# A change to a kernel

A Trainium2 kernel in Tile. Each change is traced through the code before it is run; then its result is given, and at the end why.

## The inputs

From the reference program:

~~~python
D_MODEL = 2048
BATCH = 1
SEQ = 256
DEPTH = 1
N_META = 16
POOL_WINDOWS = (2, 4, 8, 16)
POOL_GROUP = 256
POOL_WIDTH = POOL_GROUP * len(POOL_WINDOWS)
MLA_HEADS = 16
Q_LORA = 512
KV_LORA = 512
QK_NOPE = 128
QK_ROPE = 64
V_DIM = 128
QK_DIM = QK_NOPE + QK_ROPE
MLA_WIDTH = MLA_HEADS * V_DIM
ROPE_THETA = 10000.0
SOFTMAX_SCALE = QK_DIM ** -0.5
D_FF = 5632
Q_BLOCK = 128
EPS = 1e-6
SPLITS = (POOL_WIDTH,
          POOL_WIDTH + Q_LORA,
          POOL_WIDTH + Q_LORA + KV_LORA,
          POOL_WIDTH + Q_LORA + KV_LORA + QK_ROPE,
          POOL_WIDTH + Q_LORA + KV_LORA + QK_ROPE + D_MODEL)
IN_COLS = POOL_WIDTH + Q_LORA + KV_LORA + QK_ROPE + 2 * D_MODEL
kernel_name = 'hybrid_pool_mla_macaron_block'
_drawn_inputs = setup_inputs
def setup_inputs(seed: int = 0) -> dict:
    key = jax.random.key(seed)
    ks = jax.random.split(key, 32)
    def dense(k, shape, fan_in):
        return jax.random.normal(k, shape, jnp.float32) * (fan_in ** -0.5)
    def gain(k, shape):
        return 1.0 + 0.1 * jax.random.normal(k, shape, jnp.float32)
    return {
        'x': jax.random.normal(ks[0], (BATCH, SEQ, D_MODEL), jnp.float32),
        'meta_tokens': jax.random.normal(ks[1], (N_META, D_MODEL), jnp.float32),
        'norm_ffn1_pre': gain(ks[2], (DEPTH, D_MODEL)),
        'norm_ffn1_post': gain(ks[3], (DEPTH, D_MODEL)),
        'ffn1_w_gu': dense(ks[4], (DEPTH, D_MODEL, 2 * D_FF), D_MODEL),
        'ffn1_w_down': dense(ks[5], (DEPTH, D_FF, D_MODEL), D_FF),
        'norm_mix_pre': gain(ks[6], (DEPTH, D_MODEL)),
        'norm_mix_post': gain(ks[7], (DEPTH, D_MODEL)),
        'w_in': dense(ks[8], (DEPTH, D_MODEL, IN_COLS), D_MODEL),
        'pool_w': dense(ks[9], (DEPTH, len(POOL_WINDOWS), POOL_GROUP, POOL_GROUP), POOL_GROUP),
        'pool_scale': gain(ks[10], (DEPTH, POOL_WIDTH)),
        'w_pool_o': dense(ks[11], (DEPTH, POOL_WIDTH, D_MODEL), POOL_WIDTH),
        'q_a_norm': gain(ks[12], (DEPTH, Q_LORA)),
        'w_q_b': dense(ks[13], (DEPTH, Q_LORA, MLA_HEADS * QK_DIM), Q_LORA),
        'kv_a_norm': gain(ks[14], (DEPTH, KV_LORA)),
        'w_kv_b': dense(ks[15], (DEPTH, KV_LORA, MLA_HEADS * (QK_NOPE + V_DIM)), KV_LORA),
        'w_mla_o': dense(ks[16], (DEPTH, MLA_WIDTH, D_MODEL), MLA_WIDTH),
        'w_out': dense(ks[17], (DEPTH, D_MODEL, D_MODEL), D_MODEL),
        'norm_ffn2_pre': gain(ks[18], (DEPTH, D_MODEL)),
        'norm_ffn2_post': gain(ks[19], (DEPTH, D_MODEL)),
        'ffn2_w_gu': dense(ks[20], (DEPTH, D_MODEL, 2 * D_FF), D_MODEL),
        'ffn2_w_down': dense(ks[21], (DEPTH, D_FF, D_MODEL), D_FF),
    }
def setup_inputs(seed=0):
    import zlib
    import numpy as np
    out = dict(_drawn_inputs(seed))
    spreads = {}
    factors = {'q_a_norm': 4.507, 'kv_a_norm': 3.482, 'pool_scale': 3.089}
    for name, (base, spread) in spreads.items():
        noise = np.random.default_rng([zlib.crc32(name.encode()), seed]).standard_normal(out[name].shape)
        drawn = base * np.exp(spread * noise) if base else spread * noise
        out[name] = __import__('jax').numpy.asarray(drawn.astype(out[name].dtype))
    for name, factor in factors.items():
        out[name] = (out[name] * factor).astype(out[name].dtype)
    return out
~~~

## The kernel

This version passes the check below.

~~~python
import math
from contextlib import ExitStack
import numpy as np
import concourse.bass as bass
import concourse.tile as tile
from concourse import mybir
F32 = mybir.dt.float32
F32R = mybir.dt.float32r
AF = mybir.ActivationFunctionType
ALU = mybir.AluOpType
P = 128
DM = 2048
NMETA = 16
L = 272
R = 256
KD = DM // P
DFF = 5632
KF = DFF // P
HEADS = 16
EPS = 1e-6
SCALE = 192.0 ** -0.5
WINDOWS = (2, 4, 8, 16)
CH, PT = 8, 4
RAW, HL = 5, 6
WARM = (3, 7)
GAP, SPACE = 4, 12
G_F1PRE, G_F1POST, G_MPRE, G_MPOST, G_F2PRE, G_F2POST = (16 * i for i in range(6))
G_PS, G_QA, G_KVA = 96, 104, 108
NG = 112
C_COS, C_SIN, C_MASK, C_KPE, C_FREE = 0, 272, 544, 960, 1232
SLOT = KD * L
class Nothing:
    def __getattr__(self, name):
        return self
    def __getitem__(self, key):
        return self
    def __call__(self, *args, **kwargs):
        return self
    def __enter__(self):
        return self
    def __exit__(self, *args):
        return False
class Weights:
    def __init__(self, nc, raw, parts, src, order, tick):
        self.nc, self.raw, self.parts, self.src, self.tick = nc, raw, parts, src, tick
        self.plan = order
        self.total = 0 if order is None else -(-len(order) // CH)
        self.order = []
        self.loaded, self.split = {}, {}
        self.n_loaded = self.n_split = 0
    def load(self, upto):
        while self.n_loaded < min(upto, self.total):
            c = self.n_loaded
            t = self.raw.tile([P, CH * P], F32, tag="raw", name=f"raw{c}")
            step = PT * P if c == 0 else CH * P
            for a in range(0, CH * P, step):
                self.nc.sync.dma_start(t[:, a : a + step], self.src[c, :, a : a + step])
            self.loaded[c] = t
            self.n_loaded += 1
    def divide(self, upto):
        nc = self.nc
        n = PT * P
        while self.n_split < min(upto, self.total * CH // PT):
            p = self.n_split
            c, half = divmod(p, CH // PT)
            t = self.loaded[c][:, half * n : (half + 1) * n]
            hi = self.parts.tile([P, n], F32R, tag="hi", name=f"hi{p}")
            lo = self.parts.tile([P, n], F32R, tag="lo", name=f"lo{p}")
            nc.scalar.activation(hi, t, AF.Copy)
            nc.vector.tensor_tensor(lo, t, hi.bitcast(F32), op=ALU.subtract)
            self.split[p] = (hi, lo)
            self.n_split += 1
    def take(self, *tiles):
        n = len(tiles)
        room = PT - len(self.order) % PT
        if room < n:
            self.order += [None] * room
        at = len(self.order)
        self.order += tiles
        if self.plan is None:
            return Nothing(), Nothing()
        assert self.plan[at : at + n] == list(tiles)
        p, j = divmod(at, PT)
        self.load((p + HL - 1) * PT // CH + RAW)
        self.divide(p + min(HL - 1, p // 2 + 2))
        for _ in tiles:
            self.tick()
        hi, lo = self.split[p]
        s = slice(j * P, (j + n) * P)
        return hi[:, s], lo[:, s]
class Later:
    def __init__(self):
        self.now, self.due = 0, []
    def __call__(self, *steps):
        at = self.now
        for delay, run in steps:
            at += delay
            self.due.append((at, run))
        self.due.sort(key=lambda d: d[0])
    def tick(self):
        self.now += 1
        while self.due and self.due[0][0] <= self.now:
            self.due.pop(0)[1]()
    def flush(self):
        while self.due:
            self.due.pop(0)[1]()
def build(nc, tc, ctx, hT, wsrc, gains_d, const_d, tables_d, out, order):
    mm = nc.tensor.matmul
    act = nc.scalar.activation
    dve = nc.vector
    pool_e = nc.gpsimd
    keep = ctx.enter_context(tc.tile_pool(name="keep", bufs=1))
    raw = ctx.enter_context(tc.tile_pool(name="raw", bufs=RAW))
    parts = ctx.enter_context(tc.tile_pool(name="parts", bufs=HL))
    big = ctx.enter_context(tc.tile_pool(name="big", bufs=9))
    tmp = ctx.enter_context(tc.tile_pool(name="tmp", bufs=6))
    psum = ctx.enter_context(tc.tile_pool(name="psum", bufs=8, space=bass.MemoryType.PSUM))
    later = Later()
    W = Weights(nc, raw, parts, wsrc, order, later.tick)
    def slot(cols, dt, name):
        t = big.tile([P, SLOT], dt, tag="S", name=name)
        return t[:, :cols]
    def slot3(n, m, dt, name):
        return slot(n * m, dt, name).rearrange("p (a b) -> p a b", a=n)
    def bank(name):
        return psum.tile([P, 512], F32, tag="ps", name=name)
    def temp(name):
        return tmp.tile([P, L], F32, tag="tmp", name=name)
    h = slot3(KD, L, F32, "h")
    gains = keep.tile([P, NG], F32, tag="gains", name="gains")
    const = keep.tile([P, 2 * P], F32, tag="const", name="const")
    nc.scalar.dma_start(gains, gains_d)
    zero = temp("zero")
    dve.memset(zero, 0.0)
    act(zero[:, P : P + 1], zero[:, :1], AF.Copy)
    for a, n, c in ((0, 1, 1), (1, 1, 2), (2, 2, 4), (4, 2, RAW)):
        nc.sync.dma_start(h[:, a : a + n, :], hT[:, a : a + n, :])
        W.load(c)
    pool_e.dma_start(const, const_d)
    ident, ones = const[:, :P], const[:, P:]
    eps = keep.tile([P, 2], F32, tag="eps", name="eps")
    pool_e.memset(eps[:, 0:1], EPS)
    pool_e.memset(eps[:, 1:2], 4 * EPS)
    acc = keep.tile([P, L], F32, tag="acc", name="acc")
    rs = keep.tile([P, L], F32, tag="rs", name="rs")
    small = keep.tile([P, 16], F32, tag="small", name="small")
    def gain(col, k):
        return gains[:, col + k : col + k + 1]
    class Two:
        def __init__(self, n, T, name, src=None):
            self.T, self.at = T, 16 * T
            self.s = [src or slot(self.at, F32R, f"{name}{i}") for i in range(-(-n // 8))]
            self.s = [a[:, : self.at].rearrange("p (a b c) -> p a b c", a=8, b=2) for a in self.s]
        def hi(self, k, t=None):
            return self.s[k // 8][:, k % 8, 0, self.T - (t or self.T) :]
        def lo(self, k, t=None):
            return self.s[k // 8][:, k % 8, 1, self.T - (t or self.T) :]
        def both(self, k, t):
            return self.s[k // 8][:, k % 8, :, self.T - t :]
    def mm3(o, w, x, first, last):
        (wh, wl), (xh, xl) = w, x
        mm(o, wh, xh, start=first, stop=False)
        mm(o, wh, xl, start=False, stop=False)
        mm(o, wl, xh, start=False, stop=last)
    def mm_wide(b, w, x, k, first, last):
        mm(b.rearrange("p (b c) -> p b c", b=2), w[0], x.both(k, R), start=first, stop=last,
           skip_group_check=True)
        mm(b[:, :R], w[1], x.hi(k, R), start=False, stop=last, skip_group_check=True)
    def join(b, s):
        act(s, b[:, R:], AF.Copy)
        return GAP, lambda: dve.tensor_tensor(s, b[:, :R], s, op=ALU.add)
    def warm(n, x=ident):
        b = bank("warm")
        for _ in range(n):
            mm(b[:, :P], x[:, :P], x[:, :P], start=True, stop=True)
    def rms_sums(sources, T, n, half=False):
        b = bank("rms")
        tt = (0, P, L - P)[: 3 if T == L else 2]
        m, c0 = len(tt), 400
        for i, s in enumerate(sources):
            for j, t0 in enumerate(tt):
                mm(b[:, c0 + j : c0 + j + 1], s[:, t0 : t0 + P], ones[:, :1],
                   start=i == 0 and j == 0, stop=i == len(sources) - 1, skip_group_check=True)
        sd = tmp.tile([P, 4], F32, tag="sd", name="sd", bufs=2)
        f = 4 if half else 1
        act(sd[:, :m], b[:, c0 : c0 + m], AF.Sqrt, scale=f / n, bias=eps[:, f // 4 : f // 4 + 1])
        dve.reciprocal(sd[:, :m], sd[:, :m])
        return b, sd
    def rms_spread(b, sd, T):
        for j, (t0, c) in enumerate(((0, 0), (P, 0), (L - P, P - NMETA))[: 3 if T == L else 2]):
            mm(b[:, t0 + c : t0 + P], sd[:, j : j + 1].to_broadcast([P, P]), ident[:, c:],
               start=True, stop=True)
    def rms(sources, T, n, half=False, wait=(0, 0)):
        b, sd = rms_sums(sources, T, n, half)
        warm(wait[0])
        rms_spread(b, sd, T)
        warm(wait[1])
        return b
    def squares(src, T, j, last=False):
        if j == 0:
            act(acc[:, :T], src, AF.Square)
            return []
        s = temp("sq")
        act(s[:, :T], src, AF.Square)
        if last:
            return [s]
        pool_e.tensor_tensor(acc[:, :T], acc[:, :T], s[:, :T], op=ALU.add)
        return []
    def load_table(func=AF.Sqrt):
        act(small[:, 15:16], eps[:, 0:1], func)
    class Stream:
        def __init__(self, T, g, update):
            self.T, self.g, self.update = T, g, update
            self.x = Two(KD, T, "x")
            self.last = []
        def step(self, s):
            k, T = s + 1, self.T
            todo = self.update(k + 1) if k + 1 < KD else ()
            if 0 <= k < KD:
                src, g, hi = h[:, k, L - T :], gain(self.g, k), self.x.hi(k)
                act(hi, src, AF.Copy, scale=g)
            for f in todo:
                f()
            if 0 <= k < KD:
                dve.scalar_tensor_tensor(self.x.lo(k), src, g, hi.bitcast(F32),
                                         op0=ALU.mult, op1=ALU.subtract)
                self.last = squares(src, T, k, k == KD - 1)
        def scale(self):
            b, sd = rms_sums([acc] + self.last, self.T, DM)
            def spread():
                rms_spread(b, sd, self.T)
                dve.tensor_copy(rs[:, : self.T], b[:, : self.T])
            return spread
    def products(names, n_k, x, T, wave, evac, stream=None, hooks={}, narrow=()):
        wide = [T == R and i not in narrow for i in range(len(names))]
        def part(i, k, b):
            t = T[i] if isinstance(T, list) else T
            w = W.take((names[i][0], k, names[i][1]))
            if wide[i]:
                mm_wide(b, w, x, k, k == 0, k == n_k - 1)
            else:
                mm3(b[:, :t], w, (x.hi(k, t), x.lo(k, t)), k == 0, k == n_k - 1)
        banks = [bank(f"w{i}") for i in range(wave)]
        if stream:
            stream.step(-2)
            stream.step(-1)
            W.divide(1)
        for k in range(n_k if wave else 0):
            if stream:
                stream.step(k)
                if k == n_k - 1:
                    spread = stream.scale()
            if k in hooks:
                hooks[k]()
            for i in range(wave):
                part(i, k, banks[i])
        if stream:
            spread()
        for i in range(wave):
            later((1 + SPACE * i, lambda i=i: evac(i, banks[i], wide[i])))
        for i in range(wave, len(names)):
            b = bank("m")
            for k in range(n_k):
                part(i, k, b)
            evac(i, b, wide[i])
    def post(names, n_k, x, T, g_post, half, wave, wait):
        t = slot3(KD, T, F32, "t")
        last = []
        def evac(j, b, wide):
            def rest():
                last.extend(squares(s, T, j, j == KD - 1))
                act(t[:, j, :], s, AF.Copy, scale=gain(g_post, j))
            if wide:
                s = temp("sum")[:, :R]
                later(join(b, s), (GAP, rest))
            else:
                s = b[:, :T]
                rest()
        products(names, n_k, x, T, wave, evac, narrow=(KD - 1,))
        later.flush()
        return t, rms([acc] + last, T, DM, half, wait)
    def advance(t, b, T, g_pre):
        def update(k):
            hk = h[:, k, L - T :]
            e = pool_e if k > 1 else dve
            return (lambda: dve.tensor_tensor(t[:, k, :], t[:, k, :], b[:, :T], op=ALU.mult),
                    lambda: e.tensor_tensor(hk, hk, t[:, k, :], op=ALU.add))
        return Stream(T, g_pre, update)
    def ffn(x, w_gu, w_down, g_post, wait):
        T = x.T
        a = Two(KF, T, "a")
        names = [(w_gu, j // 2 + (KF if j % 2 else 0)) for j in range(2 * KF)]
        gate = {}
        def evac(i, b, wide):
            j = i // 2
            u = temp("gu")[:, :T]
            scale = lambda src: dve.tensor_tensor(u, src, rs[:, :T], op=ALU.mult)
            if wide:
                first = (join(b, u), (0, lambda: scale(u)))
            else:
                scale(b[:, :T])
                first = ()
            if i % 2 == 0:
                gate[j] = u
                later(*first, (GAP, lambda: act(u, u, AF.Silu)))
                return
            hi, lo = a.hi(j), a.lo(j)
            later(*first, (GAP, lambda: dve.tensor_tensor(u, u, gate.pop(j), op=ALU.mult)),
                  (GAP, lambda: act(hi, u, AF.Copy)),
                  (GAP, lambda: dve.tensor_tensor(lo, u, hi.bitcast(F32), op=ALU.subtract)))
        products(names, KD, x.x, T, 6, evac, x)
        later.flush()
        load_table()
        return post([(w_down, j) for j in range(KD)], KF, a, T, g_post, True, 0, wait)
    warm(14, zero)
    def arrive(k):
        if k % 2 or not 2 <= k <= 10:
            return ()
        return (lambda: pool_e.dma_start(h[:, k + 4 : k + 6, :], hT[:, k + 4 : k + 6, :]),)
    t, b = ffn(Stream(L, G_F1PRE, arrive), "ffn1_w_gu", "ffn1_w_down", G_F1POST, WARM)
    x = advance(t, b, L, G_MPRE)
    MA = slot(SLOT, F32, "MA")
    pool_e.dma_start(MA[:, :C_KPE], tables_d)
    cos, sin, mask = MA[:, C_COS:C_SIN], MA[:, C_SIN:C_MASK], MA[:, C_MASK:C_KPE]
    kpe = MA[:, C_KPE:C_FREE]
    ckv = MA[:, C_FREE : C_FREE + 4 * L].rearrange("p (a b) -> p a b", a=4)
    cq = MA[:, C_FREE + 4 * L : C_FREE + 4 * L + 4 * R].rearrange("p (a b) -> p a b", a=4)
    kr = MA[:, C_FREE + 4 * L + 4 * R : C_FREE + 5 * L + 4 * R]
    CB = slot(8 * L + 8 * R, F32R, "CB")
    ckvh, ckvl = (CB[:, i * 4 * L : (i + 1) * 4 * L] for i in range(2))
    cq2 = CB[:, 8 * L : 8 * L + 8 * R].rearrange("p (a b c) -> p a b c", a=4, b=2)
    U = slot(10 * L, F32, "U")
    u = U[:, : 8 * L].rearrange("p (a b) -> p a b", a=8)
    win = [U[:, (8 + i) * L : (9 + i) * L] for i in range(2)]
    D = Two(8, R, "D")
    def rotate(o, src, s, T, lo):
        c = slice(L - T, L)
        r = temp("rot")
        def cross(q):
            a, z = 32 * q, 32 * (q ^ 1)
            dve.tensor_tensor(r[a : a + 32, :T], src[z : z + 32, :T], sin[z : z + 32, c], op=ALU.mult)
        later(*[(1, lambda q=q: cross(q)) for q in range(4)],
              (1, lambda: dve.tensor_tensor(o, src[:, :T], cos[:, c], op=ALU.mult)),
              (1, lambda: dve.tensor_tensor(o, o, r[:, :T], op=ALU.add)))
    def norm_small(src, T, g, hi, lo):
        st, last = {}, []
        def sums():
            st["b"], st["sd"] = rms_sums([acc] + last, T, 512)
        def scale(j):
            dve.tensor_tensor(src[:, j, :], src[:, j, :], st["b"][:, :T], op=ALU.mult)
        def high(j):
            act(hi(j), src[:, j, :], AF.Copy, scale=gain(g, j))
        def low(j):
            dve.scalar_tensor_tensor(lo(j), src[:, j, :], gain(g, j), hi(j).bitcast(F32),
                                     op0=ALU.mult, op1=ALU.subtract)
        later(*[(2 if j else 0, lambda j=j: last.extend(squares(src[:, j, :], T, j, j == 3))) for j in range(4)])
        later((14, sums), (6, lambda: rms_spread(st["b"], st["sd"], T)), (3, lambda: scale(0)))
        for j in range(4):
            if j:
                later((23 + j, lambda j=j: scale(j)))
            later((27 + 3 * j, lambda j=j: high(j)), (4, lambda j=j: low(j)))
    def windows(j):
        w = WINDOWS[j // 2]
        s = u[:, j, :]
        n, i = 1, 0
        while n < w:
            o = win[i]
            pool_e.tensor_tensor(o[:, 2 * n - 1 : L], s[:, 2 * n - 1 : L], s[:, n - 1 : L - n], op=ALU.add)
            s, n, i = o, 2 * n, 1 - i
        d = temp("d")
        def mean():
            dve.scalar_tensor_tensor(d[:, :R], s[:, NMETA:], 1.0 / w, u[:, j, NMETA:],
                                     op0=ALU.mult, op1=ALU.subtract)
        def high():
            act(D.hi(j), d[:, :R], AF.Copy)
        def low():
            dve.tensor_tensor(D.lo(j), d[:, :R], D.hi(j).bitcast(F32), op=ALU.subtract)
        later((9, mean), (2, high), (2, low))
    names = [("w_in", ("kv", j)) for j in range(4)] + [("w_in", ("kr", 0))]
    names += [("w_in", ("q", j)) for j in range(4)] + [("w_in", ("u", j)) for j in range(8)]
    width = [L] * 5 + [R] * 4 + [L] * 8
    def evac_in(i, b, wide):
        T = width[i]
        to = ([ckv[:, j, :] for j in range(4)] + [kr] + [cq[:, j, :] for j in range(4)]
              + [u[:, j, :] for j in range(8)])[i]
        dve.tensor_tensor(to, b[:, :T], rs[:, L - T :], op=ALU.mult)
        if i == 5:
            rotate(kpe, kr, 0, L, 0)
        if i == 10:
            norm_small(ckv, L, G_KVA, lambda j: ckvh[:, j * L : (j + 1) * L],
                       lambda j: ckvl[:, j * L : (j + 1) * L])
        if i == 12:
            norm_small(cq, R, G_QA, lambda j: cq2[:, j, 0, :], lambda j: cq2[:, j, 1, :])
        if i >= 9:
            windows(i - 9)
    products(names, KD, x.x, width, 6, evac_in, x)
    zp = slot3(KD, R, F32, "zp")
    zm = slot3(KD, R, F32, "zm")
    names = [("w_in", ("gp" if i < KD else "gm", i % KD)) for i in range(2 * KD)]
    Y = {}
    def evac_gate(i, b, wide):
        z = (zp if i < KD else zm)[:, i % KD, :]
        later(join(b, z), (0, lambda: dve.tensor_tensor(z, z, rs[:, NMETA:], op=ALU.mult)),
              (GAP, lambda: act(z, z, AF.Sigmoid)))
        if i == 8:
            Y["all"] = slot(SLOT, F32R, "Y")
            Y["y"] = Two(8, R, "y", Y["all"])
        if 8 <= i < 16:
            g, m = divmod(i - 8, 2)
            c = bank("pool")
            for k in range(2):
                mm3(c[:, :R], W.take(("pool_w", (g, k), m)), (D.hi(2 * g + k), D.lo(2 * g + k)), k == 0, k == 1)
            j, s = i - 8, gain(G_PS, i - 8)
            hi, lo = Y["y"].hi(j), Y["y"].lo(j)
            act(hi, c[:, :R], AF.Copy, scale=s)
            later((2, lambda: dve.scalar_tensor_tensor(lo, c[:, :R], s, hi.bitcast(F32),
                                                       op0=ALU.mult, op1=ALU.subtract)))
        if i == 17:
            rest = Y["all"][:, 16 * R :]
            pool_e.memset(rest.bitcast(F32), 0.0)
            for part, e in ((0, pool_e), (1, dve)):
                src = CB[:, 4 * L * part : 4 * L * (part + 1)].rearrange("p (a b) -> p a b", a=4)
                dst = rest[:, 64 + 16 * part : 64 + 16 * part + P].rearrange("p (a b) -> p a b", a=4)
                later((4, lambda e=e, dst=dst, src=src: e.tensor_copy(
                    dst[:, :, :NMETA], src[:, :, L - NMETA :].bitcast(F32))))
    products(names, KD, x.x, R, 0, evac_gate)
    later.flush()
    load_table(AF.Exp)
    yp, tail = Y["y"], Y["all"][:, 16 * R :]
    o2 = Two(HEADS, R, "o")
    QK = slot(SLOT, F32, "QK")
    at = [0]
    def ring(n, cols):
        r = []
        for _ in range(n):
            r.append(QK[:, at[0] : at[0] + cols])
            at[0] += cols
        assert at[0] <= SLOT
        return r
    q_r, k_r, qp_r, p_r, pt_r = ring(2, R), ring(2, L), ring(2, R), ring(2, 432), ring(2, 640)
    for pt in pt_r:
        pool_e.memset(pt[:, :P], 0.0)
    v_r = [MA[:, C_FREE + i * 1536 : C_FREE + (i + 1) * 1536].rearrange("p (a b) -> p a b", a=3)
           for i in range(2)]
    def proj_q(i):
        b = bank("q")
        for k in range(4):
            mm3(b[:, :R], W.take(("w_q_b", k, ("n", i))), (cq2[:, k, 0, :], cq2[:, k, 1, :]), k == 0, k == 3)
        act(q_r[i % 2], b[:, :R], AF.Copy)
    def proj_k(i):
        b = bank("k")
        for k in range(4):
            s = slice(k * L, (k + 1) * L)
            mm3(b[:, :L], W.take(("w_kv_b", k, ("k", i))), (ckvh[:, s], ckvl[:, s]), k == 0, k == 3)
        act(k_r[i % 2], b[:, :L], AF.Copy)
    def proj_qr(i):
        b = bank("qr")
        for k in range(4):
            mm3(b[:, :R], W.take(("w_q_b", k, ("r", i))), (cq2[:, k, 0, :], cq2[:, k, 1, :]), k == 0, k == 3)
        rotate(qp_r[i % 2], b, 0, R, 0)
    def proj_v(g):
        bs = [bank(f"v{i}") for i in range(3)]
        for k in range(4):
            wh, wl = W.take(*[("w_kv_b", k, ("v", 4 * g + j)) for j in range(4)])
            for part in range(2):
                h_, l_ = (CB[:, o : o + P] for o in (i * 4 * L + k * L + part * P for i in range(2)))
                mm(bs[part], h_, wh, start=k == 0, stop=False)
                mm(bs[part], h_, wl, start=False, stop=False)
                mm(bs[part], l_, wh, start=False, stop=k == 3)
            c = tail[:, 32 * k : 32 * k + P]
            mm(bs[2], c, wh, start=k == 0, stop=False)
            mm(bs[2], c, wl, start=False, stop=k == 3)
        for part in range(3):
            act(v_r[g % 2][:, part, :], bs[part], AF.Copy)
    def scores(i):
        b = bank("s")
        hp = 64 * (i % 2)
        q, k, qp = q_r[i % 2], k_r[i % 2], qp_r[(i // 2) % 2]
        for c, t0, n in ((0, 0, 144), (144, P, L)):
            mm(b[:, c : c + n], q[:, t0 : t0 + P], k[:, :n], start=True, stop=False)
            mm(b[:, c : c + n], qp[hp : hp + 64, t0 : t0 + P], kpe[hp : hp + 64, :n], start=False, stop=True)
        p = p_r[i % 2]
        st = tmp.tile([P, 6], F32, tag="st", name="st", bufs=2)
        blocks = list(enumerate(((0, 144), (144, L))))
        def greatest():
            for j, (c, n) in blocks:
                dve.tensor_tensor_reduce(p[:, c : c + n], b[:, c : c + n], mask[:, c : c + n], scale=1.0,
                                         scalar=-3.0e38, op0=ALU.add, op1=ALU.max, accum_out=st[:, j : j + 1])
            dve.tensor_scalar_mul(st[:, 2:4], st[:, 0:2], -SCALE)
        def exponents():
            for j, (c, n) in blocks:
                act(p[:, c : c + n], p[:, c : c + n], AF.Exp, scale=SCALE, bias=st[:, 2 + j : 3 + j],
                    accum_out=st[:, 4 + j : 5 + j])
        def shares():
            dve.reciprocal(st[:, 4:6], st[:, 4:6])
            dve.tensor_scalar_mul(p[:, 416:], p[:, 400:416], st[:, 5:6])
            for j, (c, n) in blocks:
                dve.tensor_scalar_mul(p[:, c : c + n], p[:, c : c + n], st[:, 4 + j : 5 + j])
        later((2, greatest), (3, exponents), (2, shares))
    def turn(i):
        b = bank("pt")
        p = p_r[i % 2]
        for c, a, n in ((P, 272, P), (2 * P, 0, P), (3 * P, 144, P), (0, 336, 96), (0, P, NMETA)):
            nc.tensor.transpose(b[:n, c : c + P], p[:, a : a + n], ident)
        pt = pt_r[i % 2]
        act(pt[:, P : 4 * P], b[:, P:], AF.Copy)
        dve.tensor_copy(pt[:NMETA, :P], b[:NMETA, :P])
        dve.tensor_copy(pt[64:96, 4 * P :], b[64:96, :P])
    def values(i):
        b = bank("o")
        v, pt = v_r[(i // 4) % 2], pt_r[i % 2]
        c = slice((i % 4) * P, (i % 4 + 1) * P)
        mm(b[:, :R], v[:, 0, c], pt[:, R : 2 * R], start=True, stop=False, skip_group_check=True)
        mm(b[:, :R], v[:, 1, c], pt[:, :R], start=False, stop=False, skip_group_check=True)
        mm(b[:, P:R], v[64:96, 2, c], pt[64:96, 4 * P :], start=False, stop=True, skip_group_check=True)
        hi, lo = o2.hi(i), o2.lo(i)
        act(hi, b[:, :R], AF.Copy)
        later((2, lambda: dve.tensor_tensor(lo, b[:, :R], hi.bitcast(F32), op=ALU.subtract)))
    def pool_out(m, ks, b):
        for k in ks:
            mm3(b[:, :R], W.take(("w_pool_o", k, m)), (yp.hi(k), yp.lo(k)), k == 0, k == 7)
        if ks[-1] == 7:
            dve.tensor_tensor(zp[:, m, :], b[:, :R], zp[:, m, :], op=ALU.mult)
    proj_qr(0)
    proj_q(0)
    proj_k(0)
    proj_v(0)
    for i in range(HEADS):
        scores(i)
        g = i // 4 + 1
        if i + 1 < HEADS:
            proj_q(i + 1)
            proj_k(i + 1)
        if i % 2 == 0 and i + 2 < HEADS:
            proj_qr(i // 2 + 1)
        if i % 4 == 1 and g < 4:
            proj_v(g)
        b = bank("po")
        pool_out(i, range(4), b)
        if i + 1 < HEADS:
            turn(i)
        pool_out(i, range(4, 8), b)
        if i + 1 < HEADS:
            values(i)
    y = Two(KD, R, "y")
    def evac_mla(m, b, wide):
        z, s = zm[:, m, :], temp("sum")[:, :R]
        def gated():
            dve.tensor_tensor(z, s, z, op=ALU.mult)
            pool_e.tensor_tensor(z, z, zp[:, m, :], op=ALU.add)
        later(join(b, s), (0, gated), (GAP + 3, lambda: act(y.hi(m), z, AF.Copy)),
              (GAP, lambda: dve.tensor_tensor(y.lo(m), z, y.hi(m).bitcast(F32), op=ALU.subtract)))
    last = HEADS - 1
    products([("w_mla_o", m) for m in range(KD)], HEADS, o2, R, 2, evac_mla,
             hooks={3: lambda: turn(last), 8: lambda: values(last)})
    later.flush()
    load_table()
    t, b = post([("w_out", m) for m in range(KD)], KD, y, R, G_MPOST, False, 6, WARM)
    t, b = ffn(advance(t, b, R, G_F2PRE), "ffn2_w_gu", "ffn2_w_down", G_F2POST, (0, 0))
    for a, n, e in ((0, 1, dve), (1, 1, dve), (3, 1, pool_e), (2, 1, dve), (4, 2, dve), (8, 1, pool_e), (6, 2, dve),
                    (9, 2, dve), (11, 1, pool_e), (12, 2, dve), (15, 1, pool_e), (14, 1, dve)):
        o, f = t[:, a : a + n, :], (b if e is dve else rs)[:, :R]
        if n > 1:
            f = f[:, None, :].to_broadcast([P, n, R])
        else:
            f = f[:, None, :]
        e.tensor_tensor(o, o, f, op=ALU.mult)
        e.tensor_tensor(o, o, h[:, a : a + n, NMETA:], op=ALU.add)
        nc.sync.dma_start(out[:, a : a + n, :], o)
        if a == 0:
            act(rs[:, :R], b[:, :R], AF.Copy)
    return W.order
def columns(name, m):
    a = np.arange(P)
    if name == "w_in":
        kind, j = m
        if kind == "kr":
            return 2048 + a % 64
        return {"u": 0, "q": 1024, "kv": 1536, "gp": 2112, "gm": 4160}[kind] + j * P + a
    if name == "w_q_b":
        kind, i = m
        if kind == "n":
            return i * 192 + a
        return (2 * i + a // 64) * 192 + P + a % 64
    if name == "w_kv_b":
        kind, i = m
        return i * 256 + (P if kind == "v" else 0) + a
    return m * P + a
def constants():
    f = np.float32
    pos = np.arange(L, dtype=f)
    inv = (f(10000.0) ** (-np.arange(0, 64, 2, dtype=f) / f(64))).astype(f)
    ang = (pos[:, None] * inv[None, :]).astype(f)
    cos, sin = np.cos(ang).T.astype(f), np.sin(ang).T.astype(f)
    mask = np.zeros((P, 416), f)
    q = np.arange(P)[:, None]
    mask[:, :144][np.arange(144)[None, :] > q + 16] = -1e30
    mask[:, 144:][np.arange(L)[None, :] > q + 144] = -1e30
    tables = np.concatenate([np.tile(cos, (4, 1)), np.tile(np.concatenate([sin, -sin]), (2, 1)), mask], 1)
    const = np.concatenate([np.eye(P, dtype=f), np.ones((P, P), f)], 1)
    return const, np.ascontiguousarray(tables)
def kernel(**inputs):
    import concourse.bacc as bacc
    from concourse.bass_utils import run_bass_kernel_spmd
    a = {k: np.asarray(v) for k, v in inputs.items()}
    dry = ExitStack()
    none = Nothing()
    order = build(none, none, dry, none, none, none, none, none, none, None)
    n = -(-len(order) // CH)
    w = np.zeros((n, P, CH, P), np.float32)
    for i, key in enumerate(order):
        if key is None:
            continue
        name, k, m = key
        src = a[name][0]
        if name == "pool_w":
            g, k = k
            src = src[g]
        c = columns(name, m)
        rows = src[k * P : (k + 1) * P]
        w[i // CH, :, i % CH, :] = rows[:, c[0] : c[0] + P] if c[-1] - c[0] == P - 1 and c[64] == c[0] + 64 else rows[:, c]
    hT = np.concatenate([a["meta_tokens"], a["x"][0]], 0).T.reshape(KD, P, L).transpose(1, 0, 2)
    gains = [a[k][0].reshape(-1, P).T for k in (
        "norm_ffn1_pre", "norm_ffn1_post", "norm_mix_pre", "norm_mix_post", "norm_ffn2_pre",
        "norm_ffn2_post", "pool_scale", "q_a_norm", "kv_a_norm")]
    const, tables = constants()
    arrays = {
        "hT": np.ascontiguousarray(hT), "w": w.reshape(n, P, CH * P),
        "gains": np.ascontiguousarray(np.concatenate(gains, 1)), "const": const, "tables": tables,
    }
    nc = bacc.Bacc("TRN2", target_bir_lowering=False, num_devices=1)
    args = [nc.dram_tensor(k, v.shape, F32, kind="ExternalInput").ap() for k, v in arrays.items()]
    out = nc.dram_tensor("out", (P, KD, R), F32, kind="ExternalOutput").ap()
    with tile.TileContext(nc) as tc, tc.manual_schedule(), ExitStack() as ctx:
        build(nc, tc, ctx, *args, out, order)
    r = run_bass_kernel_spmd(nc, [arrays], core_ids=[0])
    got = r.results[0]["out"]
    return np.ascontiguousarray(got.transpose(2, 1, 0)).reshape(1, R, DM)
~~~

## The check

Each version is built for the chip and then run in the instruction-level simulator with its race detector on. The run must end, and the outputs must be finite and agree with the reference within bounds. A version can fail by a data race, a semaphore race, a deadlock, NaN or inf, wrong values, a read of memory that it has not written, or a refusal by the build. The simulator fills memory that was never written with NaN and refuses most reads of bytes that still belong to an earlier tile. Tile gives a tile its slot at its first write; tiles of one tag take their slots in the order in which the code first writes them, while other ready work may be reordered; a deadlock over slots is found when the kernel is built. The race detector takes semaphore waits and drains, with what follows from them, as order. Queue order serves between TensorE's matmuls and transposes, except in the row-tile case below; on another engine it does not order a compute instruction's write after an earlier compute instruction's read, whatever the distance. It also counts as data races, when nothing orders them, two engines on one PSUM bank and 32-partition quadrant, reads included; two matmuls from different row tiles of one tiling mode into one bank and quadrant; and two Pool instructions in which different Q7 cores both read or both write the same 16 partitions, the cores being counted from each operand's start partition. A wait on an engine's compute instruction covers its earlier compute instructions. Most reads of SBUF or PSUM bytes last written under another tensor's name are refused, padding included.

## Change 1, to the kernel above

~~~diff
--- before.py
+++ after.py
@@ -129,14 +129,13 @@
     h = slot3(KD, L, F32, "h")
     gains = keep.tile([P, NG], F32, tag="gains", name="gains")
     const = keep.tile([P, 2 * P], F32, tag="const", name="const")
-    nc.scalar.dma_start(gains, gains_d)
+    nc.sync.dma_start(gains, gains_d)
     zero = temp("zero")
     dve.memset(zero, 0.0)
     act(zero[:, P : P + 1], zero[:, :1], AF.Copy)
-    for a, n, c in ((0, 1, 1), (1, 1, 2), (2, 2, 4), (4, 2, RAW)):
+    for a, n, c in ((0, 1, 1), (1, 1, 2), (2, 2, 4), (4, 4, RAW)):
         nc.sync.dma_start(h[:, a : a + n, :], hT[:, a : a + n, :])
         W.load(c)
-    pool_e.dma_start(const, const_d)
     ident, ones = const[:, :P], const[:, P:]
     eps = keep.tile([P, 2], F32, tag="eps", name="eps")
     pool_e.memset(eps[:, 0:1], EPS)
@@ -312,11 +311,12 @@
         later.flush()
         load_table()
         return post([(w_down, j) for j in range(KD)], KF, a, T, g_post, True, 0, wait)
-    warm(14, zero)
+    warm(10, zero)
     def arrive(k):
-        if k % 2 or not 2 <= k <= 10:
+        if k % 2 or not 4 <= k <= 10:
             return ()
-        return (lambda: pool_e.dma_start(h[:, k + 4 : k + 6, :], hT[:, k + 4 : k + 6, :]),)
+        return (lambda: nc.scalar.dma_start(const, const_d) if k == 4 else None,
+                lambda: pool_e.dma_start(h[:, k + 4 : k + 6, :], hT[:, k + 4 : k + 6, :]),)
     t, b = ffn(Stream(L, G_F1PRE, arrive), "ffn1_w_gu", "ffn1_w_down", G_F1POST, WARM)
     x = advance(t, b, L, G_MPRE)
     MA = slot(SLOT, F32, "MA")
@@ -333,15 +333,15 @@
     u = U[:, : 8 * L].rearrange("p (a b) -> p a b", a=8)
     win = [U[:, (8 + i) * L : (9 + i) * L] for i in range(2)]
     D = Two(8, R, "D")
-    def rotate(o, src, s, T, lo):
+    def rotate(o, src, T):
         c = slice(L - T, L)
         r = temp("rot")
         def cross(q):
             a, z = 32 * q, 32 * (q ^ 1)
-            dve.tensor_tensor(r[a : a + 32, :T], src[z : z + 32, :T], sin[z : z + 32, c], op=ALU.mult)
+            pool_e.tensor_tensor(r[a : a + 32, :T], src[z : z + 32, :T], sin[z : z + 32, c], op=ALU.mult)
         later(*[(1, lambda q=q: cross(q)) for q in range(4)],
-              (1, lambda: dve.tensor_tensor(o, src[:, :T], cos[:, c], op=ALU.mult)),
-              (1, lambda: dve.tensor_tensor(o, o, r[:, :T], op=ALU.add)))
+              (1, lambda: pool_e.tensor_tensor(o, src[:, :T], cos[:, c], op=ALU.mult)),
+              (1, lambda: pool_e.tensor_tensor(o, o, r[:, :T], op=ALU.add)))
     def norm_small(src, T, g, hi, lo):
         st, last = {}, []
         def sums():
@@ -385,7 +385,7 @@
               + [u[:, j, :] for j in range(8)])[i]
         dve.tensor_tensor(to, b[:, :T], rs[:, L - T :], op=ALU.mult)
         if i == 5:
-            rotate(kpe, kr, 0, L, 0)
+            rotate(kpe, kr, L)
         if i == 10:
             norm_small(ckv, L, G_KVA, lambda j: ckvh[:, j * L : (j + 1) * L],
                        lambda j: ckvl[:, j * L : (j + 1) * L])
@@ -394,7 +394,9 @@
         if i >= 9:
             windows(i - 9)
     products(names, KD, x.x, width, 6, evac_in, x)
-    zp = slot3(KD, R, F32, "zp")
+    zp_rest = slot(SLOT, F32, "zp")
+    zp = zp_rest[:, : KD * R].rearrange("p (a b) -> p a b", a=KD)
+    zp_rest = zp_rest[:, KD * R :]
     zm = slot3(KD, R, F32, "zm")
     names = [("w_in", ("gp" if i < KD else "gm", i % KD)) for i in range(2 * KD)]
     Y = {}
@@ -428,20 +430,22 @@
     load_table(AF.Exp)
     yp, tail = Y["y"], Y["all"][:, 16 * R :]
     o2 = Two(HEADS, R, "o")
-    QK = slot(SLOT, F32, "QK")
-    at = [0]
+    VP = slot(4096, F32R, "VP")
+    v_h, v_l = (VP[:, i * 1024 : (i + 1) * 1024].rearrange("p (a b) -> p a b", a=2) for i in range(2))
+    pt_r = [VP[:, 2048 + i * 1024 : 2048 + (i + 1) * 1024].rearrange("p (a b) -> p a b", a=2) for i in range(2)]
+    for pt in pt_r:
+        pool_e.memset(pt[:, :, :P].bitcast(F32), 0.0)
+    rest_r = [zp_rest[:, i * P : (i + 1) * P] for i in range(2)]
+    at = [C_FREE]
     def ring(n, cols):
         r = []
         for _ in range(n):
-            r.append(QK[:, at[0] : at[0] + cols])
+            r.append(MA[:, at[0] : at[0] + cols])
             at[0] += cols
         assert at[0] <= SLOT
         return r
-    q_r, k_r, qp_r, p_r, pt_r = ring(2, R), ring(2, L), ring(2, R), ring(2, 432), ring(2, 640)
-    for pt in pt_r:
-        pool_e.memset(pt[:, :P], 0.0)
-    v_r = [MA[:, C_FREE + i * 1536 : C_FREE + (i + 1) * 1536].rearrange("p (a b) -> p a b", a=3)
-           for i in range(2)]
+    q_r, k_r, qp_r, p_r = ring(2, R), ring(2, L), ring(2, R), ring(2, 432)
+    v_rest = ring(1, 512)[0]
     def proj_q(i):
         b = bank("q")
         for k in range(4):
@@ -457,7 +461,9 @@
         b = bank("qr")
         for k in range(4):
             mm3(b[:, :R], W.take(("w_q_b", k, ("r", i))), (cq2[:, k, 0, :], cq2[:, k, 1, :]), k == 0, k == 3)
-        rotate(qp_r[i % 2], b, 0, R, 0)
+        c = temp("qr")
+        act(c[:, :R], b[:, :R], AF.Copy)
+        rotate(qp_r[i % 2], c, R)
     def proj_v(g):
         bs = [bank(f"v{i}") for i in range(3)]
         for k in range(4):
@@ -470,8 +476,12 @@
             c = tail[:, 32 * k : 32 * k + P]
             mm(bs[2], c, wh, start=k == 0, stop=False)
             mm(bs[2], c, wl, start=False, stop=k == 3)
-        for part in range(3):
-            act(v_r[g % 2][:, part, :], bs[part], AF.Copy)
+        for part in range(2):
+            act(v_h[:, part, :], bs[part], AF.Copy)
+        act(v_rest, bs[2], AF.Copy)
+        for part in range(2):
+            later((1, lambda part=part: dve.tensor_tensor(
+                v_l[:, part, :], bs[part], v_h[:, part, :].bitcast(F32), op=ALU.subtract)))
     def scores(i):
         b = bank("s")
         hp = 64 * (i % 2)
@@ -503,16 +513,20 @@
         for c, a, n in ((P, 272, P), (2 * P, 0, P), (3 * P, 144, P), (0, 336, 96), (0, P, NMETA)):
             nc.tensor.transpose(b[:n, c : c + P], p[:, a : a + n], ident)
         pt = pt_r[i % 2]
-        act(pt[:, P : 4 * P], b[:, P:], AF.Copy)
-        dve.tensor_copy(pt[:NMETA, :P], b[:NMETA, :P])
-        dve.tensor_copy(pt[64:96, 4 * P :], b[64:96, :P])
+        act(pt[:, 0, P:], b[:, P:], AF.Copy)
+        act(pt[:NMETA, 0, :P], b[:NMETA, :P], AF.Copy)
+        later((2, lambda: dve.tensor_tensor(pt[:, 1, P:], b[:, P:], pt[:, 0, P:].bitcast(F32), op=ALU.subtract)),
+              (0, lambda: dve.tensor_tensor(pt[:NMETA, 1, :P], b[:NMETA, :P], pt[:NMETA, 0, :P].bitcast(F32),
+                                            op=ALU.subtract)),
+              (0, lambda: dve.tensor_copy(rest_r[i % 2][64:96, :], b[64:96, :P])))
     def values(i):
         b = bank("o")
-        v, pt = v_r[(i // 4) % 2], pt_r[i % 2]
+        pt, rest = pt_r[i % 2], rest_r[i % 2]
         c = slice((i % 4) * P, (i % 4 + 1) * P)
-        mm(b[:, :R], v[:, 0, c], pt[:, R : 2 * R], start=True, stop=False, skip_group_check=True)
-        mm(b[:, :R], v[:, 1, c], pt[:, :R], start=False, stop=False, skip_group_check=True)
-        mm(b[:, P:R], v[64:96, 2, c], pt[64:96, 4 * P :], start=False, stop=True, skip_group_check=True)
+        for part, s in ((0, slice(R, 2 * R)), (1, slice(0, R))):
+            mm3(b[:, :R], (v_h[:, part, c], v_l[:, part, c]), (pt[:, 0, s], pt[:, 1, s]), part == 0, part == 1)
+            if part == 0:
+                mm(b[:, P:R], v_rest[64:96, c], rest[64:96, :], start=False, stop=False, skip_group_check=True)
         hi, lo = o2.hi(i), o2.lo(i)
         act(hi, b[:, :R], AF.Copy)
         later((2, lambda: dve.tensor_tensor(lo, b[:, :R], hi.bitcast(F32), op=ALU.subtract)))
@@ -527,21 +541,20 @@
     proj_v(0)
     for i in range(HEADS):
         scores(i)
-        g = i // 4 + 1
+        if i:
+            values(i - 1)
         if i + 1 < HEADS:
             proj_q(i + 1)
             proj_k(i + 1)
         if i % 2 == 0 and i + 2 < HEADS:
             proj_qr(i // 2 + 1)
-        if i % 4 == 1 and g < 4:
-            proj_v(g)
+        if i and i % 4 == 0:
+            proj_v(i // 4)
         b = bank("po")
-        pool_out(i, range(4), b)
+        pool_out(i, range(6), b)
         if i + 1 < HEADS:
             turn(i)
-        pool_out(i, range(4, 8), b)
-        if i + 1 < HEADS:
-            values(i)
+        pool_out(i, range(6, 8), b)
     y = Two(KD, R, "y")
     def evac_mla(m, b, wide):
         z, s = zm[:, m, :], temp("sum")[:, :R]
~~~

### Trace

1. Hunks in order.
- Prologue: `gains` moves to the sync queue; h chunks 6 and 7 join the fourth load; the `const` DMA leaves.
- `warm(10, zero)` replaces 14. `arrive` starts at k = 4 and issues `const` on the scalar queue there.
- `rotate`: all six products and sums go from VectorE to GpSimd; the signature shrinks.
- `zp_rest`: the last 256 columns of the zp slot get a name.
- The `QK` slot becomes `VP` (4096 columns F32R: `v_h`, `v_l`, two `pt_r`). `rest_r` lies in `zp_rest`; the rings move to `MA` from column 1232, with `v_rest` after them.
- `proj_qr`: PSUM is copied to `temp("qr")` before `rotate`.
- `proj_v`: high and low parts, one buffer instead of two.
- `turn`: high and low parts of the transposed shares.
- `values`: mm3 over split parts plus one F32 product in the middle.
- Main loop: `values(i - 1)` after `scores(i)`, `proj_v(i // 4)` at i = 4, 8, 12, and pool_out cut 6 + 2.

2. Are all h chunks loaded before use? The first loop gives chunks 0, 1, 2-3 and 4-7. `arrive(k)` takes k = 4, 6, 8, 10 and loads 8-9, 10-11, 12-13, 14-15. `update(k + 1)` with k + 1 = 4 runs in step(2), while chunk 8 is read in step(7), where k = 8. All sixteen are covered.

3. Is `const` written before its first reader? The opening warm uses `zero`, and the squares use no constant. The first reader is `rms_sums` through `ones[:, :1]`, called by `stream.scale()` at k = 15. The DMA is issued in step(2), so it precedes that read in code order. `lambda: ... if k == 4 else None` parses as one lambda, and for the other k it returns None harmlessly. `warm(10, zero)` reads columns 0-127 of `zero`, which the memset filled.

4. Do the rings fit in MA? 2·256 + 2·272 + 2·256 + 2·432 = 2432, so from 1232 they end at 3664; `v_rest` ends at 4176, within 4352. The old tenants ckv, kr and cq have been consumed before `later.flush()`. They are the same tile, so writes are ordered by tracked dependencies. kpe at 960-1231 and the mask at 544-959 are not overlapped. VP uses 2048 + 2048 = 4096 columns of a slot of the same tag that QK had, so the slot count is unchanged.

5. Are the `pt` bytes written before `values`? For pt_r[0], the memset covers columns 0-127 of both halves. `act(pt[:, 0, P:], b[:, P:])` writes 128-511, and its PSUM source is filled by transposes at 128, 256 and 384. The low half is due 2 ticks after `turn(i)`; `pool_out(i, range(6, 8), b)` calls `take` twice, and the second tick fires it. `values(i)` comes in the next trip, so the write precedes the read in code. `rest_r[i % 2][64:96, :]` comes at the same due time; its source rows 64-95 of b are written by the (0, 336, 96) transpose. For the last head, hooks 3 and 8 are separated by 5·2 ticks. This closes.

6. Is `v` still the right group? At i = 4, `values(3)` runs before `proj_v(1)`, so group 0 is read in full before it is overwritten. `v_l` is due at ticks 1 and 2, with six pool_out ticks following. `values(4)` follows in trip 5. In `values`, key block 0 pairs with pt[256:512] and block 1 with pt[0:256], as before; the `rest` product hits columns P:R on partitions 64-95 between accumulations with `start=False`. Only the first matmul starts, so nothing is cleared. Its 32-row product lies between full-row products that also span its rows. Whether the detector takes it as a different row tile cannot be settled from the code, but the earlier version's 64:96 product sat in the same group too.

7. Operands of `rotate` on GpSimd: may they be PSUM? For kpe, src is `kr` in MA, SBUF. For heads, src is `c = temp("qr")`, filled by `act(c[:, :R], b[:, :R], AF.Copy)`. `cos` and `sin` are in MA. No GpSimd operand is in PSUM, so that rule of the Trainium skill's PSUM page is kept.

8. Which Q7 cores touch which partitions in `rotate`? Unroll `cross(q)` with a = 32q and z = 32(q^1), cores counted from each operand's start:
- cross(0): reads src 32-63 with cores 0 and 1, writes r 0-31.
- cross(1): reads src 0-31 with cores 0 and 1, writes r 32-63.
- cross(2): reads src 96-127 with cores 0 and 1, writes r 64-95.
- cross(3): reads src 64-95 with cores 0 and 1, writes r 96-127.
The next instruction, `pool_e.tensor_tensor(o, src[:, :T], cos[:, c], op=ALU.mult)`, starts at partition 0: core 2 reads src 32-47, core 3 reads 48-63, and core 6 reads 96-111. So src 32-47 is read by core 0 in cross(0) and by core 2 in the full product. The check counts two Pool instructions whose different cores both read the same 16 partitions, if nothing orders them.

9. Does anything order them? The full product writes `o`, which is kpe or qp_r, and reads src and cos. The crosses write r and read src and sin. They share src only as readers, so a tracker of RAW, WAR and WAW has no edge. The final sum reads r, so it waits for the crosses, but it comes after the full product. The Trainium skill's GPSIMD page says consecutive Pool instructions are no barrier between cores and that a semaphore wait is needed.

10. Could an indirect wait cover it? In the attention trips GpSimd holds only rotates. For qp_r[1], made by proj_qr(1) at i = 0, the full product has no earlier reader of o in this role. For qp_r[0] at i = 2, it waits for scores(0) and scores(1) on TensorE, which consumed the previous rotation and not this one's crosses. The wait on the ACT copy c is already met at cross(0), before any cross completed. One tick between them adds matmuls, which do not depend on the crosses. No line closes the pair; the 96-111 pair and the kpe call have the same shape.

11. r 32-47 is written by core 0 in cross(1) and read by core 2 in the final sum, but that is RAW and gets a wait. The four cross writes are disjoint.

12. Weighing: space, initialization, tick distances and group rotation close. The unordered reads of src by different Q7 cores occur in every `rotate`, on every schedule, first for kpe during the w_in phase. Neither wrong values nor deadlock has a supporting line. The remaining doubt is whether the build adds an ordering between Pool reads on its own. The forecast is a data race between the cross products and the full product.

Verdict before the run: it fails with a data race (chance of passing: 20 in 100).

### Result

The version passed the check.

## Why change 1 passed

A near version read memory that it had not written, or went out of bounds:

~~~text
RuntimeError: Attempt to read data for sbuf tensor VP_13127 (id: 2022) accessed memory that's potentially conflicting with
  - D0_9764 (line 121, 
~~~

From that version to this one:

~~~diff
--- before.py
+++ after.py
@@ -334,5 +334,5 @@
     win = [U[:, (8 + i) * L : (9 + i) * L] for i in range(2)]
     D = Two(8, R, "D")
-    def rotate(o, src, s, T, lo):
+    def rotate(o, src, T):
         c = slice(L - T, L)
         r = temp("rot")
@@ -386,5 +386,5 @@
         dve.tensor_tensor(to, b[:, :T], rs[:, L - T :], op=ALU.mult)
         if i == 5:
-            rotate(kpe, kr, 0, L, 0)
+            rotate(kpe, kr, L)
         if i == 10:
             norm_small(ckv, L, G_KVA, lambda j: ckvh[:, j * L : (j + 1) * L],
@@ -464,5 +464,5 @@
         c = temp("qr")
         act(c[:, :R], b[:, :R], AF.Copy)
-        rotate(qp_r[i % 2], c, 0, R, 0)
+        rotate(qp_r[i % 2], c, R)
     def proj_v(g):
         bs = [bank(f"v{i}") for i in range(3)]
@@ -525,6 +525,7 @@
         c = slice((i % 4) * P, (i % 4 + 1) * P)
         for part, s in ((0, slice(R, 2 * R)), (1, slice(0, R))):
-            mm3(b[:, :R], (v_h[:, part, c], v_l[:, part, c]), (pt[:, 0, s], pt[:, 1, s]), part == 0, False)
-        mm(b[:, P:R], v_rest[64:96, c], rest[64:96, :], start=False, stop=True, skip_group_check=True)
+            mm3(b[:, :R], (v_h[:, part, c], v_l[:, part, c]), (pt[:, 0, s], pt[:, 1, s]), part == 0, part == 1)
+            if part == 0:
+                mm(b[:, P:R], v_rest[64:96, c], rest[64:96, :], start=False, stop=False, skip_group_check=True)
         hi, lo = o2.hi(i), o2.lo(i)
         act(hi, b[:, :R], AF.Copy)
@@ -551,8 +552,8 @@
             proj_v(i // 4)
         b = bank("po")
-        pool_out(i, range(7), b)
+        pool_out(i, range(6), b)
         if i + 1 < HEADS:
             turn(i)
-        pool_out(i, range(7, 8), b)
+        pool_out(i, range(6, 8), b)
     y = Two(KD, R, "y")
     def evac_mla(m, b, wide):
~~~

The easiest place to break is the low half of the transposed shares. `turn(i)` writes the high half at once, but the low half and `rest_r` only through `later((2, ...), (0, ...), (0, ...))`, and `tick` runs once per tile taken. `values(i)` now comes in the next trip, after `scores(i + 1)`, which takes no tile. The only ticks in between are those of `pool_out(i, range(6, 8), b)`. It makes two takes, and the second fires the three writes before `values(i)` is issued.

The near version had `range(7, 8)`: one tick. `values(0)` was then written in program order before the write of `pt[:, 1, P:]`. It read columns 256 to 511 of that half, while the memset had covered only 0 to 127. The message names `VP` as read and `D0` as the owner of the bytes. That fits this half, since the high half is written directly and `v_l` has many ticks before its first use; the exact read is likely, as the message does not print it.

The rule is from the check and the message: a read that comes before its own tile's first write of those bytes finds the earlier tenant, if the bytes had one. The last head has ten ticks between its hooks at 3 and 8.

On a chip. No chip run of this version is shown, and a pass in the simulator leaves that open.

The trace in hindsight. Steps 8 to 10 went wrong as a verdict. The core count in step 8 is right, but step 9 said "a tracker of RAW, WAR and WAW has no edge", and step 12 turned that into a forecast, though it admitted that the build might add an ordering. The run reported no race, so likely the build orders such Pool pairs; no printed line or message shows how. What Tile adds between Pool instructions was assumed, not shown. The GPSIMD page's hazard concerns a read of bytes another core wrote; for that pair, the crosses and the final sum on `r`, step 11 already found the wait.

Step 6 says `v_l` is due at ticks 1 and 2. The two `later` calls are separate, each with delay 1, so both fire at the next tick. It also left the 64:96 product open: the check counts row tiles of one tiling mode, and the neighbours use all 128 rows.

Step 5 counted the deciding two ticks correctly, but the weighing gave it no place as the riskiest access.

To carry over. When a consumer is moved relative to a producer deferred by a tick counter, count the takes between scheduling and use against the delay. Do not turn an edge that is merely not visible in the code into a certain race when the build may insert a wait there.
